# Two modulated layers of Hyena, mLSTM, attention, RG-LRU mixing and gated FFN

A Trainium2 kernel in Tile, and a series of changes to it. Each change is traced through the code, then its result is given.

The kernel runs two layers, each a modulated norm, a mixer of four branches, an output projection and a gated feed-forward part, on 256 tokens of width 2048. Weights stream by DMA into five `raw` slots, and `_split` turns each piece into a `hi` and a `lo` tile, so that `product` forms every product from three matmuls in PSUM. `ada` computes the modulation columns in small portions between the projections, and `norm` hands out its activations through `Lazy`, one tile at a time. `spectra` computes the Hyena filters' spectra once, with two interleaved generators per layer, and keeps them in DRAM. Tagged pools share a fixed number of slots, and the scheduler derives all semaphores from the reads and writes of each tile.

## The inputs

The reference program's inputs, by name, type and shape:

~~~text
x: float32 [1, 256, 2048]
c: float32 [1, 2048]
w_in: float32 [2, 2048, 5392]
b_in: float32 [2, 5392]
w_out: float32 [2, 2048, 2048]
norm_mix_g: float32 [2, 2048]
norm_ffn_g: float32 [2, 2048]
ada_w: float32 [2, 2048, 12288]
ada_b: float32 [2, 12288]
lru_conv_w: float32 [2, 4, 512]
lru_conv_b: float32 [2, 512]
lru_wa: float32 [2, 2, 8, 64, 64]
lru_ba: float32 [2, 2, 512]
lru_wx: float32 [2, 2, 8, 64, 64]
lru_bx: float32 [2, 2, 512]
lru_lambda: float32 [2, 2, 512]
att_q_norm_g: float32 [2, 64]
att_k_norm_g: float32 [2, 64]
hy_conv_w: float32 [2, 3, 1536]
hy_conv_b: float32 [2, 1536]
hy_w1: float32 [2, 17, 64]
hy_b1: float32 [2, 64]
hy_w2: float32 [2, 64, 64]
hy_b2: float32 [2, 64]
hy_w3: float32 [2, 64, 2048]
hy_sin_freq: float32 [2, 64]
hy_decay: float32 [2, 2048]
hy_skip: float32 [2, 2, 512]
ml_norm_g: float32 [2, 512]
ffn_w1: float32 [2, 2048, 5632]
ffn_w3: float32 [2, 2048, 5632]
ffn_w2: float32 [2, 5632, 2048]
final_g: float32 [2048]
~~~

## The kernel

This version passes the check below. Parts that the changes do not touch are left out, as marked.

~~~python
import math
from contextlib import ExitStack
import numpy as np
import concourse.bacc as bacc
import concourse.bass as bass
import concourse.tile as tile
from concourse import mybir
from concourse.bass_utils import run_bass_kernel_spmd
F32 = mybir.dt.float32
F32R = mybir.dt.float32r
AF = mybir.ActivationFunctionType
ALU = mybir.AluOpType
AX = mybir.AxisListType
PSUM = bass.MemoryType.PSUM
P = 128
DEPTH = 2
D = 2048
T = 256
KT = D // P
DFF = 5632
FB = DFF // P
EPS = 1e-6
PARTS = ((0, 15), (15, 30), (30, 44))
BIG = 1e30
_W = dict(b_in=43, nmix=16, nffn=16, ada_b=96, lcw=16, lcb=4, lba=8, lbx=8, lam=8, qg=1, kg=1,
          hcw=36, hcb=12, skip=8, mlg=4, hb1=1, hb2=1, hsf=1, fin=16)
COL = {}
# ... lines 28 to 31 left out
NPAR = _o
_A_X, _A_G, _B_Q, _B_K, _B_V, _C_U, _D_Q, _D_K, _D_V, _D_O, _GATES = (
# ... lines 34 to 50 left out
IN_BLOCKS = _in_columns()
GATE_ROWS = np.concatenate([np.arange(4), 32 + np.arange(4), 64 + np.arange(4), 96 + np.arange(4)])
GATE_COLS = np.concatenate([_GATES + np.arange(4), _GATES + 8 + np.arange(4),
                            _GATES + 4 + np.arange(4), _GATES + 12 + np.arange(4)])
def _out_rows():
    r = [1024 + np.arange(1024)]
    for i in range(4):
        r += [512 + 64 * i + np.arange(64), 512 + 64 * (i + 4) + np.arange(64)]
    return np.concatenate(r + [np.arange(512)])
OUT_ROWS = _out_rows()
def _constants():
# ... lines 62 to 84 left out
    col = np.tile(np.arange(64, dtype=f), T // 64)
# ... lines 86 to 133 left out
def _layout(i):
# ... lines 135 to 142 left out
    gate[:, :, GATE_ROWS] = win[:, :, GATE_COLS]
    o["w_gate"] = gate.reshape(DEPTH, KT, P, P).transpose(0, 2, 1, 3)
    o["w_out"] = a["w_out"][:, OUT_ROWS].reshape(DEPTH, KT, P, 8, 256).transpose(0, 3, 2, 1, 4)
    w13 = np.stack([a["ffn_w1"], a["ffn_w3"]], axis=2).reshape(DEPTH, KT, P, 2, FB, P)
    o["w13"] = w13.transpose(0, 4, 2, 1, 3, 5).reshape(DEPTH, FB, P, KT, 256)
    o["w2"] = a["ffn_w2"].reshape(DEPTH, FB, P, 8, 256).transpose(0, 3, 2, 1, 4)
    o["ada"] = a["ada_w"].transpose(0, 2, 1).reshape(DEPTH, 96, P, D)
    def cols(v):
        return v.reshape(-1, P).T
    par = np.zeros((P, DEPTH, NPAR), np.float32)
    for l in range(DEPTH):
        def put(name, v):
            par[:v.shape[0], l, COL[name]:COL[name] + v.shape[1]] = v
# ... lines 156 to 158 left out
        put("b_in", b.T)
        put("nmix", cols(a["norm_mix_g"][l]))
        put("nffn", cols(a["norm_ffn_g"][l]))
        put("ada_b", cols(a["ada_b"][l]))
        put("lcw", cols(a["lru_conv_w"][l]))
        put("lcb", cols(a["lru_conv_b"][l]))
# ... lines 165 to 167 left out
        put("qg", np.tile(a["att_q_norm_g"][l], 2)[:, None])
        put("kg", np.tile(a["att_k_norm_g"][l], 2)[:, None])
# ... lines 170 to 172 left out
        put("mlg", cols(a["ml_norm_g"][l]))
        put("hb1", a["hy_b1"][l][:, None])
        put("hb2", a["hy_b2"][l][:, None])
        put("hsf", a["hy_sin_freq"][l][:, None])
        put("fin", cols(a["final_g"]))
    o["par"] = par
    lg = np.zeros((DEPTH, P, 2, 2, 4, P), np.float32)
    for k, name in enumerate(("lru_wa", "lru_wx")):
        w = a[name]
        for b in range(8):
            h = 64 * (b % 2)
            lg[:, h:h + 64, k, :, b // 2, h:h + 64] = w[:, :, b].transpose(0, 2, 1, 3)
    o["lru_w"] = lg.reshape(DEPTH, P, 16 * P)
    o["hy_w1"] = a["hy_w1"]
    o["hy_w2"] = a["hy_w2"]
    o["hy_w3"] = a["hy_w3"]
    o["hy_decay"] = a["hy_decay"]
    for k, v in _constants().items():
        o["k_" + k] = v
    return {k: np.ascontiguousarray(v) for k, v in o.items()}
LEAD, OUT_LEAD = 3, 5
class Lazy:
    def __init__(self, n, make):
        self.n, self.make, self.made = n, make, []
    def __len__(self):
        return self.n
    def __getitem__(self, k):
        while len(self.made) <= k:
            self.made.append(self.make(len(self.made)))
        return self.made[k]
class Net:
    NRAW, NHL, NADA = 5, 3, 2
    BUFS = dict(h=16, y=16, p=8, s=11, e=5)
    TAGS = dict(h="h", hw="h", dec="h", w3="h", pl="h",
                dft="y", spec="y", sl="y", yc="y", yd="y", yb="y", ya="y", g="y", lr="y", li="y", ad="p",
                p="p",
                he="s", hz="s", vt="s", hn="s", mask="s", gs="s", bs="s", ve="s", ht="s", hd="s",
                rope="s", perm="s", avt="s", aq="s", lw="s", xc="s", lh="s", lb="s",
                hsq="e", hs="e", ta="e", tb="e", me="e", pe="e", pt="e", lt="e")
    def __init__(self, ctx, tc, d):
        self.tc, self.nc, self.d = tc, tc.nc, d
        self.n = 0
        self.last = None
        e = ctx.enter_context
        self.cp = e(tc.tile_pool(name="cp", bufs=1))
        self.wp = e(tc.tile_pool(name="wp", bufs=self.NHL))
        self.sp = e(tc.tile_pool(name="sp", bufs=1))
        self.tp = e(tc.tile_pool(name="tp", bufs=5))
        self.yp = e(tc.tile_pool(name="yp", bufs=12))
        self.pa = e(tc.tile_pool(name="pa", bufs=3, space=PSUM))
        self.pm = e(tc.tile_pool(name="pm", bufs=5, space=PSUM))
        nc = self.nc
        self.par = self.cp.tile([P, DEPTH, NPAR], F32, name="par")
        nc.sync.dma_start(self.par, d["par"])
        self.ident = self.cp.tile([P, P], F32, name="ident")
        nc.sync.dma_start(self.ident, d["k_ident"])
        self.misc = self.cp.tile([P, 16], F32, name="misc")
        nc.sync.dma_start(self.misc, d["k_misc"])
        self.one = self.misc[:, 0:1]
    def nm(self, s):
        self.n += 1
        return f"{s}_{self.n}"
    def slot(self, s, dt=F32):
        tag = self.TAGS[s]
        return self.sp.tile([P, 512], dt, tag=tag, name=self.nm(s), bufs=self.BUFS[tag])
    def tmp(self, s, tag="tmp"):
        return self.tp.tile([P, T], F32, tag=tag, name=self.nm(s))
    def mtmp(self, s):
        return self.tmp(s, "mtmp")
    def tiny(self, n, s="v", tag="tiny"):
        t = self.yp.tile([P, 20], F32, tag=tag, name=self.nm(s))
        return t[:, :n]
    def bank(self, s="m"):
        return self.pm.tile([P, 512], F32, tag="m", name=self.nm(s))
    def pc(self, l, name, i=0, n=1):
        c = COL[name] + i
        return self.par[:, l, c:c + n]
    def load(self, dst, src):
        if self.last is None:
            self.nc.sync.dma_start(dst, src)
        else:
            with self.tc.issue_after(self.last):
                self.nc.sync.dma_start(dst, src)
    def weights(self, items):
        self.items = items
        self.n_dma = self.n_split = self.n_use = 0
        self.raw, self.hl = {}, {}
    def _load(self):
        ap, n = self.items[self.n_dma]
        t = self.wp.tile([P, 1024], F32, tag="raw", name=self.nm("raw"), bufs=self.NRAW)
        self.last = self.nc.sync.dma_start(t[:, :n], ap).ins
        self.raw[self.n_dma] = t
        self.n_dma += 1
    def _split(self):
        k = self.n_split
        n = self.items[k][1]
        t = self.raw.pop(k)
        with self.tc.high_priority(offset=1500):
            hi = self.wp.tile([P, 1024], F32R, tag="hi", name=self.nm("hi"))
            lo = self.wp.tile([P, 1024], F32R, tag="lo", name=self.nm("lo"))
            self.nc.scalar.activation(hi[:, :n], t[:, :n], AF.Copy)
            self.nc.vector.tensor_tensor(lo[:, :n], t[:, :n], hi[:, :n].bitcast(F32), ALU.subtract)
        self.hl[k] = (hi, lo)
        self.n_split += 1
    def next_weights(self):
        k = self.n_use
        while self.n_dma < min(len(self.items), k + self.NRAW):
            self._load()
        while self.n_split < min(len(self.items), k + self.NHL):
            self._split()
        self.n_use += 1
        return self.hl.pop(k)
    def abank(self):
        return self.pa.tile([P, 512], F32, tag="a", name=self.nm("a"))
    def product(self, banks, acts, m):
        mm = self.nc.tensor.matmul
        nk = len(acts)
        per = 8 // m
        for done in range(0, nk, per):
            use = [acts[done + i] for i in range(min(per, nk - done))]
            for ps in banks:
                hi, lo = self.next_weights()
                for i, a in enumerate(use):
                    for b in range(m):
                        o = ps[:, b * T:(b + 1) * T]
                        c = slice((i * m + b) * P, (i * m + b + 1) * P)
                        first = done + i == 0
                        last = done + i == nk - 1
                        mm(o, hi[:, c], a[:, :T], start=first and b == 0, stop=False, skip_group_check=True)
                        mm(o, hi[:, c], a[:, T:], start=False, stop=False, skip_group_check=True)
                        mm(o, lo[:, c], a[:, :T], start=False, stop=last, skip_group_check=True)
    def products(self, n, lead, acts):
        banks = [self.abank() if i < 3 else self.bank("a") for i in range(lead)]
        self.product(banks, acts, 2)
        yield from banks
        for _ in range(n - lead):
            ps = self.abank()
            self.product([ps], acts, 2)
            yield ps
    def split(self, dst, src):
        self.nc.scalar.activation(dst[:, :T], src, AF.Copy)
        self.nc.vector.tensor_tensor(dst[:, T:], src, dst[:, :T].bitcast(F32), ALU.subtract)
    def ada_init(self, order):
        nc = self.nc
        self.cb = self.cp.tile([P, D], F32, name="cb")
        nc.sync.dma_start(self.cb, self.d["c"].to_broadcast([P, D]))
        nc.scalar.activation(self.cb, self.cb, AF.Silu)
        self.mod = [self.cp.tile([P, 96], F32, name=f"mod{l}") for l in range(DEPTH)]
        self.acc = [self.cp.tile([P, 96, 2], F32, name=f"acc{l}") for l in range(DEPTH)]
        self.ada_items = [(l, b, h) for l, b in order for h in range(2)]
        self.ada_at = 0
        self.part = self.cp.tile([P, 32, 2], F32, name="part")
        self.ada_left = 0.0
    def ada(self, n, wide=False):
        nc = self.nc
        self.ada_left += n
        while self.ada_left >= 0.999 and self.ada_at < len(self.ada_items):
            self.ada_left -= 1
            l, b, h = self.ada_items[self.ada_at]
            self.ada_at += 1
            if wide and self.ada_at % 3:
                for q in range(2):
                    c = slice(h * 1024 + q * 512, h * 1024 + q * 512 + 512)
                    t = self.slot("ad")
                    self.load(t, self.d["ada"][l, b, :, c])
                    nc.vector.scalar_tensor_tensor(t, t, 1.0, self.cb[:, c], ALU.mult, ALU.mult,
                                                   accum_out=self.part[:, b, q:q + 1])
                nc.vector.tensor_tensor(self.acc[l][:, b, h:h + 1], self.part[:, b, 0:1], self.part[:, b, 1:2], ALU.add)
                if h == 1:
                    self.ada_sum(l, b)
                continue
            t = self.wp.tile([P, 1024], F32, tag="ada", name=self.nm("ada"), bufs=self.NADA)
            self.load(t, self.d["ada"][l, b, :, h * 1024:(h + 1) * 1024])
            nc.vector.scalar_tensor_tensor(t, t, 1.0, self.cb[:, h * 1024:(h + 1) * 1024], ALU.mult, ALU.mult,
                                           accum_out=self.acc[l][:, b, h:h + 1])
            if h == 1:
                self.ada_sum(l, b)
    def ada_sum(self, l, b):
        self.nc.vector.scalar_tensor_tensor(self.mod[l][:, b:b + 1], self.acc[l][:, b, 0:1], self.acc[l][:, b, 1:2],
                                            self.pc(l, "ada_b", b), ALU.add, ALU.add)
    def modc(self, l, j, k=0, n=1):
        return self.mod[l][:, j * 16 + k:j * 16 + k + n]
    def rsqrt(self, v, n):
        nc = self.nc
        r, a = self.tiny(n, "r"), self.tiny(n, "a")
        nc.scalar.activation(a, v, AF.Sqrt)
        nc.vector.reciprocal(r, a)
        b, c = self.tiny(n, "b"), self.tiny(n, "c")
        nc.vector.tensor_tensor(b, r, r, ALU.mult)
        nc.vector.scalar_tensor_tensor(b, b, -0.5, v, ALU.mult, ALU.mult)
        nc.vector.scalar_tensor_tensor(c, b, 1.5, r, ALU.add, ALU.mult)
        return c
    def square(self, k):
        nc = self.nc
        if k == 0:
            self.sq = self.cp.tile([P, T], F32, tag="sq", name=self.nm("sq"))
            nc.scalar.activation(self.sq, self.x[0], AF.Square)
            self.sqs = [self.sq]
            return
        t = self.tmp("sq")
        nc.scalar.activation(t, self.x[k], AF.Square)
        if k < KT - 2:
            nc.gpsimd.tensor_tensor(self.sq, self.sq, t, ALU.add)
        else:
            self.sqs.append(t)
    def rstd(self):
        nc = self.nc
        ps = self.bank("ss")
        for n, sq in enumerate(self.sqs):
            for tt in range(2):
                nc.tensor.matmul(ps[:, tt:tt + 1], sq[:, tt * P:(tt + 1) * P], self.one, start=n + tt == 0, stop=n == 2,
                                 skip_group_check=True)
        v, r = self.tiny(2), self.tiny(2)
        nc.vector.tensor_scalar(v, ps[:, :2], 1.0 / D, EPS, ALU.mult, ALU.add)
        nc.gpsimd.tensor_tensor(r, v, self.misc[:, 6:8], ALU.pow)
        pb = self.bank("rb")
        for tt in range(2):
            nc.tensor.transpose(pb[:, tt * P:(tt + 1) * P], r[:, tt:tt + 1].to_broadcast([P, P]), self.ident)
        return pb[:, :T]
    def norm(self, l, gname, jsh, jsc):
        nc = self.nc
        rb = self.rstd()
        def make(k):
            if self.first:
                self.ada(4, wide=True)
                self.first = k < KT - 1
            g = self.tiny(1, "g", "tinyn")
            nc.vector.scalar_tensor_tensor(g, self.modc(l, jsc, k), 1.0, self.pc(l, gname, k), ALU.add, ALU.mult)
            t = self.tmp("h")
            nc.vector.scalar_tensor_tensor(t, self.x[k], g, rb, ALU.mult, ALU.mult)
            h = self.slot("h", F32R)
            sh = self.modc(l, jsh, k)
            nc.scalar.activation(h[:, :T], t, AF.Identity, bias=sh)
            nc.vector.scalar_tensor_tensor(h[:, T:], t, sh, h[:, :T].bitcast(F32), ALU.add, ALU.subtract)
            return h
        return Lazy(KT, make)
    def dft(self):
        k = []
        for i in range(5):
            t = self.slot("dft")
            self.load(t, self.d["k_dft"][:, i])
            k.append(t)
        return k
    def sine(self, ps, b, sf):
        nc = self.nc
        z, n = self.mtmp("z"), self.mtmp("n")
        hi = float(np.float32(2 * math.pi))
        lo = float(2 * math.pi - np.float64(np.float32(2 * math.pi)))
        magic = 1.5 * 2.0 ** 23
        q = slice(0, 64)
        nc.vector.tensor_scalar(z[q], ps, b[q], sf[q], ALU.add, ALU.mult)
        nc.vector.tensor_scalar(n[q], z[q], 1.0 / (2 * math.pi), magic, ALU.mult, ALU.add)
        nc.vector.tensor_scalar(n[q], n[q], magic, None, ALU.subtract)
        nc.vector.scalar_tensor_tensor(z[q], n[q], -hi, z[q], ALU.mult, ALU.add)
        nc.vector.scalar_tensor_tensor(z[q], n[q], -lo, z[q], ALU.mult, ALU.add)
        nc.vector.tensor_scalar(z[q], z[q], 3.1415925, -3.1415925, ALU.min, ALU.max)
        h = self.mtmp("sin")
        nc.scalar.activation(h[q], z[q], AF.Sin)
        return h
    def spectra(self):
        nc, d = self.nc, self.d
        ft = self.mtmp("feat")
        nc.sync.dma_start(ft[:17, :], d["k_feat"])
        w, dc, w3 = [], [], {}
        for l in range(DEPTH):
            w.append(self.slot("hw"))
            nc.sync.dma_start(w[l][:17, 0:64], d["hy_w1"][l])
            nc.sync.dma_start(w[l][:64, 64:128], d["hy_w2"][l])
        for l in range(DEPTH):
            dc.append(self.slot("dec"))
            nc.sync.dma_start(dc[l][:4, :], d["hy_decay"][l].rearrange("(q c) -> q c", q=4))
            nc.scalar.activation(dc[l][:4, :], dc[l][:4, :], AF.Abs)
            for q in range(4):
                w3[l, q] = self.slot("w3")
                nc.sync.dma_start(w3[l, q][:64, :], d["hy_w3"][l, :, q * 512:(q + 1) * 512])
        dft = self.dft()
        h = [ft[:17, :]] * DEPTH
        for c, n, b in ((0, 17, "hb1"), (64, 64, "hb2")):
            for l in range(DEPTH):
                ps = self.bank()
                nc.tensor.matmul(ps[:64, :T], w[l][:n, c:c + 64], h[l], start=True, stop=True)
                h[l] = self.sine(ps[:64, :T], self.pc(l, b), self.pc(l, "hsf"))[:64, :]
        self.kept = nc.dram_tensor("spectra", (DEPTH, 2, 2, 3, P, 512), F32, kind="Internal").ap()
        self.rs = [[None, None] for _ in range(DEPTH)]
        for l in range(DEPTH):
            both = [self.spectrum(l, o, dft, h[l], w3, dc[l]) for o in range(2)]
            while both:
                both = [g for g in both if next(g, self) is not self]
    def spectrum(self, l, o, dft, h2, w3, dc):
        nc = self.nc
        hs = {}
        sq = self.slot("hsq")
        for dr in range(2):
            q = o * 2 + dr
            dec = self.bank()
            nc.tensor.matmul(dec, self.ident[:4, q:q + 1].to_broadcast([4, P]), dc[:4, :], start=True, stop=True)
            yield
            for tt in range(2):
                ps = self.bank()
                nc.tensor.matmul(ps, h2[:, tt * P:(tt + 1) * P], w3[l, q][:64, :], start=True, stop=True)
                e = self.slot("he")
                nc.scalar.activation(e, dec, AF.Exp, scale=self.misc[:, 4 + tt:5 + tt])
                nc.vector.tensor_tensor(e, ps, e, ALU.mult)
                hs[dr, tt] = e
                if dr == 0 and tt == 0:
                    nc.scalar.activation(sq, e, AF.Square)
                else:
                    s = self.slot("hs")
                    nc.scalar.activation(s, e, AF.Square)
                    nc.gpsimd.tensor_tensor(sq, sq, s, ALU.add)
                yield
        pl, mi = {}, {}
        for tt in range(2):
            f, b = hs[0, tt], hs[1, tt]
            m, mn = self.misc[:, 3 - 3 * tt:4 - 3 * tt], self.misc[:, 8 + tt:9 + tt]
            pl[tt], mi[tt] = self.slot("pl"), b
            nc.vector.scalar_tensor_tensor(pl[tt], b, m, f, ALU.mult, ALU.add)
            nc.vector.scalar_tensor_tensor(b, b, mn, f, ALU.mult, ALU.add)
            yield
        def tf(cols, src, tiles):
            ps = self.bank()
            for tt in range(2):
                nc.tensor.matmul(ps, cols(tt), src[tt], start=tt == 0, stop=tt == 1)
            for k, c in tiles:
                for hf in range(2):
                    if (k, hf) not in sl:
                        sl[k, hf] = self.slot("sl")
                    nc.scalar.activation(sl[k, hf][:, c * T:(c + 1) * T], ps[:, hf * T:(hf + 1) * T], AF.Copy)
        sl = {}
        tf(lambda tt: dft[tt][:, 0:P], pl, [(0, 0)])
        yield
        tf(lambda tt: dft[2][:, tt * T:tt * T + P], mi, [(0, 1), (1, 0)])
        yield
        tf(lambda tt: dft[2][:, tt * T + P:tt * T + T], pl, [(1, 1)])
        yield
        tf(lambda tt: dft[tt][:, P:2 * P], pl, [(2, 0)])
        yield
        tf(lambda tt: dft[tt][:, 3 * P:4 * P], mi, [(2, 1)])
        for (k, hf), t in sl.items():
            nc.scalar.dma_start(self.kept[l, hf, o, k], t)
        ps = self.bank()
        for ci in range(4):
            nc.tensor.matmul(ps[:, ci:ci + 1], sq[:, ci * P:(ci + 1) * P], self.one, start=True, stop=True)
        v = self.tiny(4)
        nc.vector.tensor_scalar(v, ps[:, :4], EPS, None, ALU.add)
        self.rs[l][o] = self.rsqrt(v, 4)
        yield
    def spectra_of(self, l, hf):
        s = []
        for o in range(2):
            s.append([self.slot("spec") for _ in range(3)])
            for k in range(3):
                self.load(s[o][k], self.kept[l, hf, o, k])
        return s
    def taps(self, src, dst, w, b, left):
        nc = self.nc
        nc.scalar.activation(dst, src, AF.Identity, bias=b, scale=w[left])
        for j, wj in enumerate(w):
            s = left - j
            if s > 0:
                nc.vector.scalar_tensor_tensor(dst[:, s:], src[:, :T - s], wj, dst[:, s:], ALU.mult, ALU.add)
            elif s < 0:
                nc.vector.scalar_tensor_tensor(dst[:, :s], src[:, -s:], wj, dst[:, :s], ALU.mult, ALU.add)
    def hyena(self, l, hf, pv, dft, spec, rs):
        nc = self.nc
        z = []
        for part in range(3):
            dst = self.slot("hz")
            for ci in range(2):
                ch = part * 4 + hf * 2 + ci
                self.taps(pv[part][:, ci * T:(ci + 1) * T], dst[:, ci * T:(ci + 1) * T],
                          [self.pc(l, "hcw", j * 12 + ch) for j in range(3)], self.pc(l, "hcb", ch), 1)
            z.append(dst)
        cur = z[0]
        for o in range(2):
            pt = self.bank()
            for tt in range(2):
                for ci in range(2):
                    nc.tensor.transpose(pt[:, tt * T + ci * P:tt * T + (ci + 1) * P],
                                        cur[:, ci * T + tt * P:ci * T + (tt + 1) * P], self.ident)
            vt = self.slot("vt")
            nc.scalar.activation(vt, pt, AF.Copy)
            ys = []
            for i in range(2):
                pu = self.bank()
                for c, base in ((0, 0), (1, 2)):
                    for tt in range(2):
                        nc.tensor.matmul(pu[:, c * T:(c + 1) * T], dft[tt][:, (base + i) * P:(base + i + 1) * P],
                                         vt[:, tt * T:(tt + 1) * T], start=tt == 0, stop=tt == 1)
                ta, tb = self.slot("ta"), self.slot("tb")
                s0 = spec[o][0 if i == 0 else 2]
                nc.vector.tensor_tensor(ta, pu, s0, ALU.mult)
                if i == 0:
                    nc.vector.tensor_tensor(tb, pu, spec[o][1], ALU.mult)
                else:
                    v3 = lambda t: t.rearrange("p (a b) -> p a b", a=2)
                    nc.vector.tensor_tensor(v3(tb), v3(pu), v3(s0)[:, ::-1, :], ALU.mult)
                nc.gpsimd.tensor_tensor(ta[:, :T], ta[:, :T], ta[:, T:], ALU.subtract)
                nc.gpsimd.tensor_tensor(tb[:, :T], tb[:, :T], tb[:, T:], ALU.add)
                ys.append((ta, tb))
            py = self.bank()
            nxt = self.slot("hn")
            for ci in range(2):
                o_ = py[:, ci * T:(ci + 1) * T]
                for i in range(2):
                    for c in range(2):
                        nc.tensor.matmul(o_, ys[i][c][:, ci * P:(ci + 1) * P],
                                         dft[3 + i][:, c * T:(c + 1) * T], start=(i, c) == (0, 0), stop=(i, c) == (1, 1))
                n_ = nxt[:, ci * T:(ci + 1) * T]
                nc.scalar.activation(n_, cur[:, ci * T:(ci + 1) * T], AF.Copy, scale=self.pc(l, "skip", o * 4 + hf * 2 + ci))
                k = hf * 2 + ci
                nc.vector.scalar_tensor_tensor(n_, o_, rs[o][:, k:k + 1], n_, ALU.mult, ALU.add)
            nc.vector.tensor_tensor(nxt, nxt, z[1 + o], ALU.mult)
            cur = nxt
        out = []
        for ci in range(2):
            y = self.slot("yc", F32R)
            self.split(y, cur[:, ci * T:(ci + 1) * T])
            out.append(y)
        return out
# ... lines 593 to 795 left out
    def softplus(self):
        nc = self.nc
        lam = self.cp.tile([P, DEPTH, 8], F32, name="lam")
        x, z, z2, s = (self.cp.tile([P, DEPTH, 8], F32, name=n) for n in ("sx", "sz", "sz2", "ss"))
        for l in range(DEPTH):
            nc.vector.tensor_copy(lam[:, l], self.pc(l, "lam", 0, 8))
        nc.scalar.activation(x, lam, AF.Abs)
        nc.scalar.activation(x, x, AF.Exp, scale=-1.0)
        nc.vector.tensor_scalar(z, x, 2.0, None, ALU.add)
        nc.vector.reciprocal(z, z)
        nc.vector.tensor_tensor(z, z, x, ALU.mult)
        nc.vector.tensor_tensor(z2, z, z, ALU.mult)
        nc.vector.tensor_scalar(s, z2, 2.0 / 17, 2.0 / 15, ALU.mult, ALU.add)
        for k in range(13, 0, -2):
            nc.vector.tensor_tensor(s, s, z2, ALU.mult)
            nc.vector.tensor_scalar(s, s, 2.0 / k, None, ALU.add)
        nc.vector.tensor_tensor(s, s, z, ALU.mult)
        nc.vector.tensor_scalar(lam, lam, -1.0, 0.0, ALU.mult, ALU.max)
        nc.vector.tensor_tensor(s, s, lam, ALU.add)
        self.sp4 = self.cp.tile([P, DEPTH, 8], F32, name="sp4")
        self.sp8 = self.cp.tile([P, DEPTH, 8], F32, name="sp8")
        nc.vector.tensor_scalar(self.sp4, s, 4.0, None, ALU.mult)
        nc.vector.tensor_scalar(self.sp8, s, -8.0, None, ALU.mult)
    def rglru(self, l, px):
# ... lines 820 to 833 left out
        def cut(j):
            return slice(j * T, (j + 1) * T)
# ... lines 836 to 848 left out
        for dr, i, j in it:
            k = dr * 4 + i * 2 + j
            nc.scalar.activation(r[dr, i][:, cut(j)], r[dr, i][:, cut(j)], AF.Exp, scale=self.sp8[:, l, k:k + 1])
        hs = [None, None]
        for dr in range(2):
            for i in range(2):
                a, s, u = r[dr, i], th[dr, i], gi[dr, i]
                nc.scalar.activation(s, s, AF.Sqrt)
                nc.vector.scalar_tensor_tensor(u, a, 1.0, u, ALU.add, ALU.mult)
                nc.gpsimd.tensor_tensor(s, s, xc[i], ALU.mult)
                nc.vector.tensor_tensor(u, u, s, ALU.mult)
                e = 0 if dr == 0 else T - 1
                nc.vector.memset(a.rearrange("p (a b) -> p a b", a=2)[:, :, e:e + 1], 0.0)
                if dr == 0:
                    hs[i] = self.slot("lh")
                    nc.vector.tensor_tensor_scan(hs[i], a, u, 0.0, ALU.mult, ALU.add)
                else:
                    hb = self.slot("lb")
                    nc.vector.tensor_tensor_scan(hb[:, ::-1], a[:, ::-1], u[:, ::-1], 0.0, ALU.mult, ALU.add)
                    nc.vector.tensor_tensor(hs[i], hs[i], hb, ALU.add)
        return hs
    def gated(self, h, g, s):
        out = []
        for i in range(2):
            self.nc.vector.tensor_tensor(h[i], h[i], g[i], ALU.mult)
            for j in range(2):
                y = self.slot(s, F32R)
                self.split(y, h[i][:, j * T:(j + 1) * T])
                out.append(y)
        return out
    def proj(self, l, h, blk, func=AF.Identity, scale=False):
        nc = self.nc
        ps = next(self.banks)
        o = self.slot("p")
        for b in range(2):
            c = slice(b * T, (b + 1) * T)
            if scale:
                nc.scalar.activation(o[:, c], ps[:, c], func, bias=self.bqs[:, l, blk - 12 + b:blk - 11 + b],
                                     scale=P ** -0.5)
            else:
                nc.scalar.activation(o[:, c], ps[:, c], func, bias=self.pc(l, "b_in", blk + b))
        self.ada(self.rate)
        return o
    def mixer(self, l, h):
        nc = self.nc
        yc = []
        self.banks = self.products(21, LEAD, h)
        dft = None
        for hf in range(2):
            pv = [self.proj(l, h, hf * 6 + i * 2) for i in range(3)]
            dft = dft or self.dft()
            spec = self.spectra_of(l, hf)
            yc += self.hyena(l, hf, pv, dft, spec, self.rs[l])
        dq = [self.proj(l, h, 12 + i * 2, scale=True) for i in range(2)]
        dk = [self.proj(l, h, 16 + i * 2) for i in range(2)]
        dv = [self.proj(l, h, 20 + i * 2) for i in range(2)]
        ps = self.abank()
        self.product([ps], h, 1)
        gates = self.mtmp("gates")
        nc.scalar.activation(gates, ps[:, :T], AF.Identity, bias=self.pc(l, "b_in", 42))
        hd = self.mlstm(l, dq, dk, dv, gates)
        pq = [self.proj(l, h, 24), self.proj(l, h, 26)]
        pkv = self.proj(l, h, 28)
        yb = self.attention(l, pq, pkv)
        px = [self.proj(l, h, 30 + i * 2) for i in range(2)]
        ha = self.rglru(l, px)
        so = [self.proj(l, h, 34 + i * 2, AF.Sigmoid) for i in range(2)]
        ga = [self.proj(l, h, 38 + i * 2, AF.Gelu_apprx_tanh) for i in range(2)]
        yd = self.gated(hd, so, "yd")
        ya = self.gated(ha, ga, "ya")
        return yc + yd + yb + ya
    def add_to_stream(self, l, acts, jg, squares, lead):
        for j, ps in enumerate(self.products(8, lead, acts)):
            for b in range(2):
                k = j * 2 + b
                self.nc.vector.scalar_tensor_tensor(self.x[k], ps[:, b * T:(b + 1) * T], self.modc(l, jg, k),
                                                    self.x[k], ALU.mult, ALU.add)
                if squares:
                    self.square(k)
            self.ada(self.rate)
    def ffn(self, l, h):
        nc = self.nc
        for p, (k0, k1) in enumerate(PARTS):
            gs = []
            for ps in self.products(k1 - k0, 1 if p else LEAD, h):
                s = self.tmp("s")
                nc.scalar.activation(s, ps[:, :T], AF.Silu)
                nc.vector.tensor_tensor(s, s, ps[:, T:], ALU.mult)
                g = self.slot("g", F32R)
                self.split(g, s)
                gs.append(g)
                self.ada(32 / 14 if p == 0 else self.rate)
            self.add_to_stream(l, gs, 5, p == len(PARTS) - 1, 1)
    def weight_items(self):
        d, it = self.d, []
        def put(aps, k0, k1, w=256):
            per = 1024 // w
            for k in range(k0, k1, per):
                n = min(per, k1 - k)
                it.extend((ap[:, k:k + n, :].rearrange("p a b -> p (a b)"), n * w) for ap in aps)
        def pairs(aps, lead, k0=0, k1=KT):
            put(aps[:lead], k0, k1)
            for ap in aps[lead:]:
                put([ap], k0, k1)
        for l in range(DEPTH):
            w = [d["w_in"][l, j] for j in range(21)]
            pairs(w[:12], LEAD)
            put([d["w_gate"][l]], 0, KT, P)
            pairs(w[12:], 1)
            pairs([d["w_out"][l, j] for j in range(8)], OUT_LEAD)
            for p, (k0, k1) in enumerate(PARTS):
                pairs([d["w13"][l, j] for j in range(k0, k1)], 1 if p else LEAD)
                pairs([d["w2"][l, j] for j in range(8)], 1, k0, k1)
        return it
    def run(self, out):
        nc, d = self.nc, self.d
        xs = self.cp.tile([P, KT, T], F32, name="x")
        self.x = [xs[:, k] for k in range(KT)]
        for q in range(4):
            nc.sync.dma_start(xs[:, q * 4:q * 4 + 4], d["xT"][:, q * 4:q * 4 + 4])
        for k in range(KT):
            self.square(k)
        order = [(0, j * 16 + k) for k in range(16) for j in (1, 0)]
        order += [(0, j * 16 + k) for j in (2, 4, 3, 5) for k in range(16)]
        order += [(1, j * 16 + k) for j in (1, 0, 2, 4, 3, 5) for k in range(16)]
        self.ada_init(order)
        self.first = True
        h = self.norm(0, "nmix", 0, 1)
        self.spectra()
        self.weights(self.weight_items())
        self.bqs = self.cp.tile([P, DEPTH, 4], F32, name="bqs")
        nc.vector.tensor_scalar(self.bqs, self.par[:, :, COL["b_in"] + 12:COL["b_in"] + 16], P ** -0.5, None, ALU.mult)
        self.softplus()
        rates = ((96 / 29, 64 / 50), (96 / 29, 0.0))
        for l in range(DEPTH):
            h = h or self.norm(l, "nmix", 0, 1)
            self.rate = rates[l][0]
            y = self.mixer(l, h)
            self.add_to_stream(l, y, 2, True, OUT_LEAD)
            h = self.norm(l, "nffn", 3, 4)
            self.rate = rates[l][1]
            self.ffn(l, h)
            h = None
        rb = self.rstd()
        for q in range(4):
            t = self.wp.tile([P, 4, T], F32, tag="raw", name=self.nm("o"), bufs=self.NRAW)
            for i in range(4):
                k = q * 4 + i
                nc.vector.scalar_tensor_tensor(t[:, i], self.x[k], self.pc(0, "fin", k), rb, ALU.mult, ALU.mult)
            nc.sync.dma_start(out[:, q * 4:q * 4 + 4], t)
def kernel(**inputs):
    arrays = _layout(inputs)
    nc = bacc.Bacc("TRN2", target_bir_lowering=False, num_devices=1)
    d = {k: nc.dram_tensor("in_" + k, v.shape, F32, kind="ExternalInput").ap() for k, v in arrays.items()}
    out = nc.dram_tensor("out_0", (P, KT, T), F32, kind="ExternalOutput").ap()
    with tile.TileContext(nc) as tc, ExitStack() as ctx:
        Net(ctx, tc, d).run(out)
    r = run_bass_kernel_spmd(nc, [{"in_" + k: v for k, v in arrays.items()}], core_ids=[0])
    return np.ascontiguousarray(r.results[0]["out_0"].transpose(2, 1, 0)).reshape(1, T, D)
~~~

## The check

Each version is built for the chip and then run in the instruction-level simulator with its race detector on. The run must end, and the outputs must be finite and agree with the reference within bounds. A version can fail by a data race (a PSUM bank conflict among them), a semaphore race, a deadlock, NaN or inf, wrong values, a read of memory that it has not written, or a refusal by the build. The simulator fills memory that was never written with NaN and refuses most reads of bytes that still belong to an earlier tile. Tile gives a tile its slot at its first write; tiles of one tag take their slots in the order in which the code first writes them, while other ready work may be reordered; a deadlock over slots is found when the kernel is built.

## Change 1, to the kernel above

~~~diff
--- before.py
+++ after.py
@@ -267,11 +267,10 @@
         k = self.n_split
         n = self.items[k][1]
         t = self.raw.pop(k)
-        with self.tc.high_priority(offset=1500):
-            hi = self.wp.tile([P, 1024], F32R, tag="hi", name=self.nm("hi"))
-            lo = self.wp.tile([P, 1024], F32R, tag="lo", name=self.nm("lo"))
-            self.nc.scalar.activation(hi[:, :n], t[:, :n], AF.Copy)
-            self.nc.vector.tensor_tensor(lo[:, :n], t[:, :n], hi[:, :n].bitcast(F32), ALU.subtract)
+        hi = self.wp.tile([P, 1024], F32R, tag="hi", name=self.nm("hi"))
+        lo = self.wp.tile([P, 1024], F32R, tag="lo", name=self.nm("lo"))
+        self.nc.scalar.activation(hi[:, :n], t[:, :n], AF.Copy)
+        self.nc.vector.tensor_tensor(lo[:, :n], t[:, :n], hi[:, :n].bitcast(F32), ALU.subtract)
         self.hl[k] = (hi, lo)
         self.n_split += 1
     def next_weights(self):
@@ -289,10 +288,10 @@
         nk = len(acts)
         per = 8 // m
         for done in range(0, nk, per):
-            use = [acts[done + i] for i in range(min(per, nk - done))]
             for ps in banks:
                 hi, lo = self.next_weights()
-                for i, a in enumerate(use):
+                for i in range(min(per, nk - done)):
+                    a = acts[done + i]
                     for b in range(m):
                         o = ps[:, b * T:(b + 1) * T]
                         c = slice((i * m + b) * P, (i * m + b + 1) * P)
~~~

The change drops the `high_priority` block around the work of `_split` and makes `product` fetch each `acts[done + i]` inside the bank loop, after `next_weights`. Two things are to be checked: whether the first-write order of `raw`, `hi` and `lo` tiles lets every slot come free without the priority, and whether a `Lazy` activation made after `next_weights` gets its `ada` loads and `h` slot before its matmul.

Call `k` of `next_weights` emits the `raw` load of item `k + 4` and the split of item `k + 2`. With five `raw` slots the load needs item `k - 1` gone; its readers, the copy and subtract of its split, stand in call `k - 3`. With three `hi` and three `lo` slots the split also needs item `k - 1` gone, and its matmuls all stand between calls `k - 1` and `k`. Each of these slots therefore waits only for work written earlier, so code order is itself a possible schedule for the weight stream without the priority.

Call 0 fills free slots only, and `self.last` becomes the load of item 4. `acts[0]` to `acts[3]` are then made: each `ada(4, wide=True)` loads behind that DMA and sums columns `16 + k` and `k` before `h` is written, and the matmul follows. In call 9 the load of item 13 needs split 8, hence the matmuls of item 5 on `acts[4]` to `acts[7]`, already made. The twenty `h`-tag tiles of `spectra` are last read inside it, so sixteen slots serve sixteen `h` tiles.

Verdict: it passes the check.

Result: the version passed the check.

## Change 2, on top of change 1

~~~diff
--- before.py
+++ after.py
@@ -190,21 +190,12 @@
     for k, v in _constants().items():
         o["k_" + k] = v
     return {k: np.ascontiguousarray(v) for k, v in o.items()}
-LEAD, OUT_LEAD = 3, 5
-class Lazy:
-    def __init__(self, n, make):
-        self.n, self.make, self.made = n, make, []
-    def __len__(self):
-        return self.n
-    def __getitem__(self, k):
-        while len(self.made) <= k:
-            self.made.append(self.make(len(self.made)))
-        return self.made[k]
+LEAD = 3
 class Net:
     NRAW, NHL, NADA = 5, 3, 2
     BUFS = dict(h=16, y=16, p=8, s=11, e=5)
     TAGS = dict(h="h", hw="h", dec="h", w3="h", pl="h",
-                dft="y", spec="y", sl="y", yc="y", yd="y", yb="y", ya="y", g="y", lr="y", li="y", ad="p",
+                dft="y", spec="y", yc="y", yd="y", yb="y", ya="y", g="y", lr="y", li="y", ad="y",
                 p="p",
                 he="s", hz="s", vt="s", hn="s", mask="s", gs="s", bs="s", ve="s", ht="s", hd="s",
                 rope="s", perm="s", avt="s", aq="s", lw="s", xc="s", lh="s", lb="s",
@@ -301,7 +292,7 @@
                         mm(o, hi[:, c], a[:, T:], start=False, stop=False, skip_group_check=True)
                         mm(o, lo[:, c], a[:, :T], start=False, stop=last, skip_group_check=True)
     def products(self, n, lead, acts):
-        banks = [self.abank() if i < 3 else self.bank("a") for i in range(lead)]
+        banks = [self.abank() for _ in range(lead)]
         self.product(banks, acts, 2)
         yield from banks
         for _ in range(n - lead):
@@ -391,10 +382,8 @@
     def norm(self, l, gname, jsh, jsc):
         nc = self.nc
         rb = self.rstd()
-        def make(k):
-            if self.first:
-                self.ada(4, wide=True)
-                self.first = k < KT - 1
+        out = []
+        for k in range(KT):
             g = self.tiny(1, "g", "tinyn")
             nc.vector.scalar_tensor_tensor(g, self.modc(l, jsc, k), 1.0, self.pc(l, gname, k), ALU.add, ALU.mult)
             t = self.tmp("h")
@@ -403,8 +392,8 @@
             sh = self.modc(l, jsh, k)
             nc.scalar.activation(h[:, :T], t, AF.Identity, bias=sh)
             nc.vector.scalar_tensor_tensor(h[:, T:], t, sh, h[:, :T].bitcast(F32), ALU.add, ALU.subtract)
-            return h
-        return Lazy(KT, make)
+            out.append(h)
+        return out
     def dft(self):
         k = []
         for i in range(5):
@@ -493,11 +482,9 @@
             for tt in range(2):
                 nc.tensor.matmul(ps, cols(tt), src[tt], start=tt == 0, stop=tt == 1)
             for k, c in tiles:
-                for hf in range(2):
-                    if (k, hf) not in sl:
-                        sl[k, hf] = self.slot("sl")
-                    nc.scalar.activation(sl[k, hf][:, c * T:(c + 1) * T], ps[:, hf * T:(hf + 1) * T], AF.Copy)
-        sl = {}
+                t = sl[k].rearrange("p h (c t) -> p h c t", c=2)[:, :, c]
+                nc.scalar.activation(t, ps.rearrange("p (h t) -> p h t", h=2), AF.Copy)
+        sl = [self.wp.tile([P, 2, 512], F32, tag=("hi", "lo")[(o + k) % 2], name=self.nm("spec")) for k in range(3)]
         tf(lambda tt: dft[tt][:, 0:P], pl, [(0, 0)])
         yield
         tf(lambda tt: dft[2][:, tt * T:tt * T + P], mi, [(0, 1), (1, 0)])
@@ -507,8 +494,8 @@
         tf(lambda tt: dft[tt][:, P:2 * P], pl, [(2, 0)])
         yield
         tf(lambda tt: dft[tt][:, 3 * P:4 * P], mi, [(2, 1)])
-        for (k, hf), t in sl.items():
-            nc.scalar.dma_start(self.kept[l, hf, o, k], t)
+        for k in range(3):
+            nc.sync.dma_start(self.kept[l, :, o, k].rearrange("h p c -> p h c"), sl[k])
         ps = self.bank()
         for ci in range(4):
             nc.tensor.matmul(ps[:, ci:ci + 1], sq[:, ci * P:(ci + 1) * P], self.one, start=True, stop=True)
@@ -892,11 +879,10 @@
         nc = self.nc
         yc = []
         self.banks = self.products(21, LEAD, h)
-        dft = None
+        dft = self.dft()
         for hf in range(2):
+            spec = self.spectra_of(l, hf)
             pv = [self.proj(l, h, hf * 6 + i * 2) for i in range(3)]
-            dft = dft or self.dft()
-            spec = self.spectra_of(l, hf)
             yc += self.hyena(l, hf, pv, dft, spec, self.rs[l])
         dq = [self.proj(l, h, 12 + i * 2, scale=True) for i in range(2)]
         dk = [self.proj(l, h, 16 + i * 2) for i in range(2)]
@@ -954,40 +940,38 @@
             pairs(w[:12], LEAD)
             put([d["w_gate"][l]], 0, KT, P)
             pairs(w[12:], 1)
-            pairs([d["w_out"][l, j] for j in range(8)], OUT_LEAD)
+            pairs([d["w_out"][l, j] for j in range(8)], LEAD)
             for p, (k0, k1) in enumerate(PARTS):
                 pairs([d["w13"][l, j] for j in range(k0, k1)], 1 if p else LEAD)
                 pairs([d["w2"][l, j] for j in range(8)], 1, k0, k1)
         return it
     def run(self, out):
         nc, d = self.nc, self.d
+        self.spectra()
         xs = self.cp.tile([P, KT, T], F32, name="x")
         self.x = [xs[:, k] for k in range(KT)]
         for q in range(4):
             nc.sync.dma_start(xs[:, q * 4:q * 4 + 4], d["xT"][:, q * 4:q * 4 + 4])
-        for k in range(KT):
-            self.square(k)
         order = [(0, j * 16 + k) for k in range(16) for j in (1, 0)]
         order += [(0, j * 16 + k) for j in (2, 4, 3, 5) for k in range(16)]
         order += [(1, j * 16 + k) for j in (1, 0, 2, 4, 3, 5) for k in range(16)]
         self.ada_init(order)
-        self.first = True
-        h = self.norm(0, "nmix", 0, 1)
-        self.spectra()
         self.weights(self.weight_items())
         self.bqs = self.cp.tile([P, DEPTH, 4], F32, name="bqs")
         nc.vector.tensor_scalar(self.bqs, self.par[:, :, COL["b_in"] + 12:COL["b_in"] + 16], P ** -0.5, None, ALU.mult)
+        for k in range(KT):
+            self.square(k)
         self.softplus()
+        self.ada(64)
         rates = ((96 / 29, 64 / 50), (96 / 29, 0.0))
         for l in range(DEPTH):
-            h = h or self.norm(l, "nmix", 0, 1)
+            h = self.norm(l, "nmix", 0, 1)
             self.rate = rates[l][0]
             y = self.mixer(l, h)
-            self.add_to_stream(l, y, 2, True, OUT_LEAD)
+            self.add_to_stream(l, y, 2, True, LEAD)
             h = self.norm(l, "nffn", 3, 4)
             self.rate = rates[l][1]
             self.ffn(l, h)
-            h = None
         rb = self.rstd()
         for q in range(4):
             t = self.wp.tile([P, 4, T], F32, tag="raw", name=self.nm("o"), bufs=self.NRAW)
~~~

The change runs `spectra` first, builds the normalised activations eagerly, moves the `sl` tiles to the `hi` and `lo` tags, and loads `dft` and `spec` before the projections. Two things are to be checked: whether three slots each of `hi` and `lo` carry all spectrum tiles through their writes to `kept`, and whether sixteen `y` slots serve `dft`, `spec` and `yc` in their new first-write order.

Each spectrum takes three `[P, 2, 512]` tiles, 4096 bytes per partition like a `hi` tile. Through `("hi", "lo")[(o + k) % 2]`, `o = 0` gets hi, lo, hi and `o = 1` gets lo, hi, lo: three of each tag per layer. The five `tf` calls cover all six pairs of `k` and `c`, so each tile is fully written before its `dma_start` into `kept`. Layer 0's six DMAs are written before layer 1's generators start, and layer 1's before the first `_split`. Three slots of each tag carry them.

In tag `y` the mixer writes five `dft`, six `spec`, two `yc`, then six `spec` and two `yc`. The first six `spec` are last read in `hyena` for `hf = 0`, ahead of `spectra_of(l, 1)`. The count is 13, then 5 + 2 + 6 + 2 = 15 of 16. Earlier holders, the `dft` of `spectra` or the last 14 `g`, have their readers earlier in the code.

The eager `norm` follows `self.ada(64)`, whose 64 halves sum the 32 columns of `mod[0]` that it reads.

Verdict: it passes the check.

Result: the version passed the check.

## Change 3, to the kernel above

~~~diff
--- before.py
+++ after.py
@@ -191,6 +191,7 @@
         o["k_" + k] = v
     return {k: np.ascontiguousarray(v) for k, v in o.items()}
 LEAD, OUT_LEAD = 3, 5
+PRE = 8
 class Lazy:
     def __init__(self, n, make):
         self.n, self.make, self.made = n, make, []
@@ -274,12 +275,15 @@
             self.nc.vector.tensor_tensor(lo[:, :n], t[:, :n], hi[:, :n].bitcast(F32), ALU.subtract)
         self.hl[k] = (hi, lo)
         self.n_split += 1
-    def next_weights(self):
+    def fetch(self):
         k = self.n_use
         while self.n_dma < min(len(self.items), k + self.NRAW):
             self._load()
         while self.n_split < min(len(self.items), k + self.NHL):
             self._split()
+    def next_weights(self):
+        k = self.n_use
+        self.fetch()
         self.n_use += 1
         return self.hl.pop(k)
     def abank(self):
@@ -393,9 +397,8 @@
         nc = self.nc
         rb = self.rstd()
         def make(k):
-            if self.first:
-                self.ada(4, wide=True)
-                self.first = k < KT - 1
+            while self.ada_at < 4 * k + 4 and not l and jsh == 0:
+                self.ada(1, wide=True)
             g = self.tiny(1, "g", "tinyn")
             nc.vector.scalar_tensor_tensor(g, self.modc(l, jsc, k), 1.0, self.pc(l, gname, k), ALU.add, ALU.mult)
             t = self.tmp("h")
@@ -458,6 +461,14 @@
             both = [self.spectrum(l, o, dft, h[l], w3, dc[l]) for o in range(2)]
             while both:
                 both = [g for g in both if next(g, self) is not self]
+                self.early(2.2)
+    def early(self, n):
+        self.ada(min(n, 64 - self.ada_at), wide=True)
+        k = min(self.ada_at // 4, KT)
+        if k:
+            self.h0[k - 1]
+        if k >= PRE and not self.n_dma:
+            self.fetch()
     def spectrum(self, l, o, dft, h2, w3, dc):
         nc = self.nc
         hs = {}
@@ -972,10 +983,10 @@
         order += [(0, j * 16 + k) for j in (2, 4, 3, 5) for k in range(16)]
         order += [(1, j * 16 + k) for j in (1, 0, 2, 4, 3, 5) for k in range(16)]
         self.ada_init(order)
-        self.first = True
-        h = self.norm(0, "nmix", 0, 1)
+        self.weights(self.weight_items())
+        self.h0 = h = self.norm(0, "nmix", 0, 1)
+        self.early(8)
         self.spectra()
-        self.weights(self.weight_items())
         self.bqs = self.cp.tile([P, DEPTH, 4], F32, name="bqs")
         nc.vector.tensor_scalar(self.bqs, self.par[:, :, COL["b_in"] + 12:COL["b_in"] + 16], P ** -0.5, None, ALU.mult)
         self.softplus()
~~~

The change adds `early`, which during `spectra` runs modulation work, makes `h0` tiles and starts the weight fetch. Two things are to be checked: whether the sixteen slots of tag `h` let `hw`, `dec`, `w3` and `pl` finish while `h0` tiles stay live until the mixer, and whether every `mod[0]` column that `make` reads has been summed by `ada` before that read.

`early(8)` makes two `h0` tiles, and each of a layer's 14 rounds adds `early(2.2)`. After layer 1's sixth round `ada_at` is 8 + 20 × 2.2 = 52, so 13 `h0` tiles exist. `hw`, `dec` and `w3` are read out by then. Rounds seven and eight write four `pl`: 13 + 4 = 17 for 16 slots, and `pl[1]` of `o = 1` waits.

No `h0` tile can leave: the mixer's first product reads `acts[12]` to `acts[15]`, and `h0[13]` is first written after that `pl`. The `pl` of `o = 0` leave after the fourth `tf`, which needs a bank. Five banks are taken. For `o = 1`, transforms one and three need the missing `pl`, and two needs `mi[1]`, overwritten only after that `pl` has read it. For `o = 0`, two and three cannot copy into `sl[1, hf]`, because in tag `y` the `sl[0, hf]` of `o = 1` come first. The fourth `tf` gets no bank, so the circle closes.

Modulation holds: four halves per `k` sum columns `16 + k` and `k`, and `make` calls `ada` until `ada_at` reaches `4 * k + 4`.

Verdict: it deadlocks.

Result: the version deadlocked.

~~~text
DeadlockException: Deadlock detected!
Tile hi_384_1492 (needed by I-1494, InstActivation from kernel.py::274) is waiting for a slot of tag 'hi' of pool 'wp' (bufs=3); all of that tag's slots are held by hi_375_1402, hi_378_1432, hi_381_1462.
Tile pl_292_959 (needed by I-960, InstTensorScalarPtr from kernel.py::500) is waiting for a slot of tag 'h' of pool 'sp' (bufs=16); all of that tag's slots are held by h_109_405, h_132_473, h_146_518, h_169_587, h_178_619, h_218_738, h_234_784, h_253_841, h_271_894, h_285_936, h_37_210, h_40_217, h_91_352, pl_286_939, pl_287_942, pl_291_956.
Tile raw_441_1758 (needed by I-1759, InstDMACopy from kernel.py::264) is waiting for a slot of tag 'raw' of pool 'wp' (bufs=5); all of that tag's slots are held by raw_377_1430, raw_380_1460, raw_383_1490, raw_386_1520, raw_438_1728.
[cut]
~~~
